# A change to a kernel

A Trainium2 kernel in Tile. Each change is traced through the code before it is run; then its result is given, and at the end why.

## The inputs

From the reference program:

~~~python
D_MODEL = 1024
BATCH = 1
SEQ = 1024
DEPTH = 1
N_MEM = 256
Q_BLOCK = 128
RMS_EPS = 1e-6
NEG_INF = -1e30
ROPE_THETA = 10000.0
POS_OFFSET_MAX = 1024
DIFF_HEADS = 8
DIFF_HALF_DIM = 32
DIFF_V_DIM = 2 * DIFF_HALF_DIM
DIFF_QK_WIDTH = DIFF_HEADS * 2 * DIFF_HALF_DIM
DIFF_WIDTH = DIFF_HEADS * DIFF_V_DIM
MLA_HEADS = 8
MLA_Q_RANK = 256
MLA_KV_RANK = 128
MLA_NOPE_DIM = 64
MLA_ROPE_DIM = 32
MLA_QK_DIM = MLA_NOPE_DIM + MLA_ROPE_DIM
MLA_V_DIM = 64
MLA_WIDTH = MLA_HEADS * MLA_V_DIM
MIX_WIDTH = DIFF_WIDTH + MLA_WIDTH
IN_SPLITS = (DIFF_QK_WIDTH,
             2 * DIFF_QK_WIDTH,
             2 * DIFF_QK_WIDTH + DIFF_WIDTH,
             2 * DIFF_QK_WIDTH + DIFF_WIDTH + MLA_Q_RANK,
             2 * DIFF_QK_WIDTH + DIFF_WIDTH + MLA_Q_RANK + MLA_KV_RANK)
IN_PROJ_WIDTH = IN_SPLITS[-1] + MLA_ROPE_DIM
MEM_HEADS = 4
MEM_HEAD_DIM = 128
MEM_WIDTH = MEM_HEADS * MEM_HEAD_DIM
N_GROUPS = 4
EXPERTS_PER_GROUP = 8
N_EXPERTS = N_GROUPS * EXPERTS_PER_GROUP
def setup_inputs(seed=0):
    out = dict(first_inputs(seed))
    for name, value in second_inputs(seed + 1).items():
        if name != "x":
            out[name + "_2"] = value
    return out
def setup_inputs(seed=0):
    import zlib
    import numpy as np
    out = dict(_drawn_inputs(seed))
    spreads = {}
    factors = {'diff_lambda_k2': 7.369,
     'norm_cross_g': 5.804,
     'norm_mem_g': 4.333,
     'b_group_router': 11.488,
     'b_expert_router': 3.342,
     'fox_q_gain_2': 7.179,
     'fox_k_gain_2': 8.0,
     'mlstm_i_bias_2': 200.0,
     'mlstm_h_gain_2': 4.057,
     'swa_q_gain_2': 8.0,
     'swa_k_gain_2': 8.0,
     'swa_sinks_2': 200.0,
     'rel_bias_2': 3.206}
    for name, (base, spread) in spreads.items():
        noise = np.random.default_rng([zlib.crc32(name.encode()), seed]).standard_normal(out[name].shape)
        drawn = base * np.exp(spread * noise) if base else spread * noise
        out[name] = jnp.asarray(drawn.astype(out[name].dtype))
    for name, factor in factors.items():
        out[name] = (out[name] * factor).astype(out[name].dtype)
    return out
~~~

## The kernel

This version passes the check below. Parts that the changes do not touch are left out, as marked.

~~~python
import math
from fractions import Fraction
from contextlib import ExitStack
import numpy as np
import concourse.bass as bass
import concourse.tile as tile
from concourse import mybir
from concourse._compat import with_exitstack
F32 = mybir.dt.float32
F32R = mybir.dt.float32r
I32 = mybir.dt.int32
U32 = mybir.dt.uint32
# ... lines 13 to 15 left out
PSUM = bass.MemoryType.PSUM
DRAM = bass.MemoryType.DRAM
P = 128
S = 1024
# ... lines 20 to 33 left out
def _gain_cols():
    col = 0
    for name, width in (
        ("norm_mix_g", 8), ("norm_cross_g", 8), ("norm_mem_g", 8), ("norm_ffn_g", 8),
        ("norm_final_g", 8), ("attn_norm_2", 8), ("ffn_norm_2", 8), ("mla_out_g", 4),
        ("mla_q_norm_g", 2), ("mla_kv_norm_g", 1), ("diff_out_g", 1), ("fox_q_gain_2", 1),
# ... lines 40 to 46 left out
class K:
    def __init__(self, ctx, tc, a, out):
        self.ctx, self.tc, self.nc, self.a, self.out = ctx, tc, tc.nc, a, out
        self.n = 0
        self.dbg = lambda *s: None
        ep = ctx.enter_context
        self.cp = ep(tc.tile_pool(name="cp", bufs=1))
        self.wp = ep(tc.tile_pool(name="wp", bufs=2))
        self.dp = ep(tc.tile_pool(name="dram", bufs=1, space=DRAM))
        self.pp = ep(tc.tile_pool(name="pp", bufs=2, space=PSUM))
    mark = staticmethod(lambda s: None)
    def nm(self, s):
        self.n += 1
        return f"{s}_{self.n}"
# ... lines 61 to 67 stand in the diff
        (eng or self.nc.vector).tensor_tensor(out, x, h.bitcast(F32), op=OP.subtract)
    def load_w(self, src, kc, f):
        nc = self.nc
        out = []
        for c0 in range(0, kc, 4):
            n = min(4, kc - c0)
            raw = self.t(self.wp, [P, 4, P], tag="wraw", bufs=3)[:, :n, :f]
            nc.sync.dma_start(raw, src[c0 * P:(c0 + n) * P, :].rearrange("(c p) f -> p c f", p=P))
            h = self.t(self.wp, [P, 4, P], F32R, tag="whi", bufs=4)[:, :n, :f]
            self.hi(h, raw)
            l = self.t(self.wp, [P, 4, P], F32R, tag="wlo", bufs=4)[:, :n, :f]
            self.lo(l, raw, h, nc.gpsimd)
# ... lines 80 to 87 left out
    def consts(self):
        nc, a, cp = self.nc, self.a, self.cp
        c = self.c = {}
        for name, shape in (("ident", [P, P]), ("ones", [P, P]), ("halves", [P, 2]), ("tri", [P, P]),
                            ("cmask", [P, P]), ("nmask", [P, P]), ("part", [P, 2]), ("stri", [P, P]), ("iota", [P, P]), ("desc", [P, 8]),
                            ("m128", [P, 7]), ("tok", [P, NB]), ("gains", [P, NGAIN])):
            c[name] = self.t(cp, shape, tag=name)
# ... lines 95 to 101 left out
    def rstd(self, pool, ss, scale, extra=1.0, eps=EPS, den=None):
        V = self.nc.vector
        n = ss.shape[1]
        v, r, t = (self.t(pool, [P, n], tag=f"rs{x}{n}", bufs=2) for x in "vrt")
        if den is None:
            V.tensor_scalar(v, ss, scale, eps, op0=OP.mult, op1=OP.add)
        else:
            V.scalar_tensor_tensor(t, den, eps, den, op0=OP.mult, op1=OP.mult)
            V.scalar_tensor_tensor(v, ss, scale, t, op0=OP.mult, op1=OP.add)
        V.tensor_scalar(r.bitcast(I32), v.bitcast(I32), -0.5, float(0x5f3759df), op0=OP.mult, op1=OP.add)
# ... lines 112 to 116 left out
    def sums(self, sq, cols, tag):
        k = cols.shape[1]
        nb = sq.shape[1] // P
# ... lines 120 to 123 left out
    def rows(self, r, tag):
        n = r.shape[1]
# ... lines 126 to 129 left out
    def norm_part(self, pool, xs, gain, t0, w, hh, hl, half=512, sqb=3, tag="T"):
# ... lines 131 to 141 left out
        for c in range(nch):
# ... lines 143 to 147 left out
            self.hi(hh[c][:, sl], y)
            self.lo(hl[c][:, sl], y, hh[c][:, sl], nc.gpsimd if c % 2 else nc.vector)
    def proj_t(self, w, hh, hl, m, ntok, sink):
        kc = len(hh)
        for t0 in range(0, ntok, 512):
# ... lines 153 to 156 left out
    def split_scaled(self, th, tl, x, c):
        c = float(np.float32(c))
        self.nc.scalar.activation(th, x, AF.Copy, scale=c)
        self.nc.vector.scalar_tensor_tensor(tl, x, c, th.bitcast(F32), op0=OP.mult, op1=OP.subtract)
    def split_sink(self, th, tl):
        def f(ps, t0, n):
            self.hi(th[:, t0:t0 + n], ps)
            self.lo(tl[:, t0:t0 + n], ps, th[:, t0:t0 + n])
        return f
    def first(self):
# ... lines 167 to 169 left out
        self.mix = [self.dp.tile([P, S], F32, name=f"mix{j}") for j in range(4)]
        self.lat = self.dp.tile([448, S], F32, name="lat")
        self.mq, self.mk = (self.dp.tile([2, 8, 96, S], F32, name=n) for n in ("mq", "mk"))
        self.mv = self.dp.tile([P, NB, 8, P], F32, name="mv")
        with ExitStack() as aes:
# ... lines 175 to 177 left out
            with tc.tile_pool(name="xp1", bufs=2) as xp:
# ... lines 179 to 183 left out
                        xs.append(x)
                    self.norm_part(xp, xs, "norm_mix_g", 0, 512, *([y[:, t0:t0 + 512] for y in z] for z in (hh, hl)))
            sp = des.enter_context(tc.tile_pool(name="dsp", bufs=1, side="right"))
            ap = aes.enter_context(tc.tile_pool(name="dap", bufs=2))
            pos = self.positions(ap)
            d = []
            def proj(j):
                self.mark("proj1")
                d.append(self.diff_proj(j, hh, hl, sp))
            def attn(j):
# ... lines 194 to 210 stand in the diff
            self.xs = [self.x[:, c] for c in range(8)]
            mes = ExitStack()
            mop = mes.enter_context(tc.tile_pool(name="mlao", bufs=1, side="right"))
            mo = [self.t(mop, [P, S], tag=f"mo{c}") for c in range(4)]
            for j in range(4):
                self.mark(f"mla{j}")
                self.mla_pair(ap, j, mo[j])
            self.mark("mem")
            self.mem_kv()
            self.mark("wout1")
            self.out_first()
            self.dbg("mo", mo)
            tp = mes.enter_context(tc.tile_pool(name="outt", bufs=1, side="right"))
            self.mark("wout2")
            mn = [self.mla_norm(tp, mo, 0)]
        with tc.tile_pool(name="outn", bufs=1) as np_:
            self.out_second(mn[0], 0)
            mn.append(self.mla_norm(tp, mo, 512, np_))
            self.out_second(mn[1], 512)
        mes.close()
    def positions(self, pool):
        nc, a = self.nc, self.a
        posi = self.t(pool, [P, S], I32, tag="dist", bufs=2)
        nc.sync.dma_start(posi, a["positions"].partition_broadcast(P))
        posk = self.t(pool, [P, S], tag="posk", bufs=1)
        nc.vector.tensor_copy(posk, posi)
        pqi = self.t(pool, [P, NB], I32, tag="pqi", bufs=1)
        nc.sync.dma_start(pqi, a["positions"].rearrange("o (b p) -> p (o b)", p=P))
        npq = self.t(pool, [P, NB], tag="npq", bufs=1)
        nc.vector.tensor_copy(npq, pqi)
        nc.vector.tensor_scalar(npq, npq, -1.0, None, op0=OP.mult)
        return posk, npq
    def mla_norm(self, tp, mo, t0, pool=None):
        mh, ml = ([self.t(pool or tp, [P, 512], F32R, tag=f"{n}{c}", bufs=1) for c in range(4)] for n in ("mlh", "mll"))
        self.norm_part(tp, [m[:, t0:t0 + 512] for m in mo], "mla_out_g", 0, 512, mh, ml, sqb=2)
        return mh, ml
    def out_first(self):
        nc, tc, a = self.nc, self.tc, self.a
        with tc.tile_pool(name="mxp", bufs=1, side="right") as mp:
            mh, ml = ([self.t(mp, [P, S], F32R, tag=f"{n}{c}") for c in range(4)] for n in ("mh", "ml"))
            for c in range(4):
                y = self.t(mp, [P, S], tag="my", bufs=1)
                nc.sync.dma_start(y, self.mix[c])
                self.hi(mh[c], y)
                self.lo(ml[c], y, mh[c], nc.gpsimd)
            for c in range(8):
                nc.sync.dma_start(self.xs[c], a["xT"][c * P:(c + 1) * P, :])
                w = self.load_w(a["w_out"][0:512, c * P:(c + 1) * P], 4, P)
                def sink(ps, t0, n):
                    nc.vector.tensor_tensor(self.xs[c][:, t0:t0 + n], ps, self.xs[c][:, t0:t0 + n], op=OP.add)
                self.proj_t(w, mh, ml, P, S, sink)
    def out_second(self, mn, t0):
        nc, a = self.nc, self.a
        for c in range(8):
            w = self.load_w(a["w_out"][512:1024, c * P:(c + 1) * P], 4, P)
            ps = self.ps()
            self.mm3(ps, [(w[i], (mn[0][i], mn[1][i])) for i in range(4)])
            nc.vector.tensor_tensor(self.xs[c][:, t0:t0 + 512], ps, self.xs[c][:, t0:t0 + 512], op=OP.add)
    def lam_const(self):
# ... lines 270 to 273 left out
        nc.vector.tensor_tensor(pr[:, 0:1], g[0:32, col:col + 1], g[0:32, col + 1:col + 2], op=OP.mult)
        nc.vector.tensor_tensor(pr[:, 1:2], g[0:32, col + 2:col + 3], g[0:32, col + 3:col + 4], op=OP.mult)
        ps = self.ps()[:, :2]
        nc.tensor.matmul(ps, self.c["ones"][0:32, :], pr, start=True, stop=True)
        e = self.t(cp, [P, 2], tag="lame")
        nc.scalar.activation(e, ps, AF.Exp)
        lam = self.t(cp, [P, 1], tag="lamc")
        nc.vector.scalar_tensor_tensor(lam, e[:, 1:2], 0.6 - 0.8, e[:, 0:1], op0=OP.add, op1=OP.subtract)
        return lam
    def latents(self, hh, hl, sp):
        nc, a = self.nc, self.a
        for f0, f in ((0, P), (P, P), (2 * P, P), (3 * P, 64)):
            w = self.load_w(a["w_lat"][:, f0:f0 + f], 8, f)
            def sink(ps, t0, n):
                y = self.t(sp, [P, 512], tag="lat", bufs=2)
                nc.scalar.copy(y[:f, :n], ps)
                nc.sync.dma_start(self.lat[f0:f0 + f, t0:t0 + n], y[:f, :n])
            self.proj_t(w, hh, hl, f, S, sink)
    def diff_proj(self, j, hh, hl, sp):
        nc, a = self.nc, self.a
        w = self.load_w(a["w_in"][:, 1024 + j * P:1024 + (j + 1) * P], 8, P)
        v = self.value_steps(w, hh, hl, sp, ("vt", 1))
        next(v)
        out = []
        for nmq, off in (("q", 0), ("k", 512)):
            w = self.load_w(a["w_in"][:, off + j * P:off + (j + 1) * P], 8, P)
            d = self.dp.tile([4, P, S], F32, name=self.nm("ds"))
            def sink(ps, t0, n):
                th, tl = (self.t(sp, [P, 512], F32R, tag=t, bufs=3) for t in ("qkh", "qkl"))
                if nmq == "q":
                    for h in range(2):
                        r = slice(64 * h, 64 * h + 64)
                        self.split_scaled(th[r], tl[r], ps[r], -(32 ** -0.5) * 2.0 ** (2 * j + h + 1))
                else:
                    self.hi(th, ps)
                    self.lo(tl, ps, th)
                for r, src in enumerate((th, tl, th, tl) if nmq == "q" else (th, th, tl, tl)):
                    nc.sync.dma_start(d[:, 32 * r:32 * r + 32, t0:t0 + n], src.bitcast(F32))
            self.proj_t(w, hh, hl, P, S, sink)
            out.append(d)
            if nmq == "q":
                vd = next(v)
        return out + [vd]
    def diff_pair(self, sp, j, d, pos, lam):
        nc, V = self.nc, self.nc.vector
        posk, npq = pos
        qd, kd, vd = d
        opair = self.t(sp, [P, S], tag="opair", bufs=1)
        den = self.row_sums(sp)
        for h in range(2):
            slope = 2.0 ** -(2 * j + h + 1)
            stk = []
            for m in range(2):
                for n, x in (("q", qd), ("k", kd)):
                    s = self.t(sp, [P, S], F32R, tag=f"s{n}{m}", bufs=2)
                    nc.sync.dma_start(s.bitcast(F32), x[2 * h + m])
                    stk.append(s)
            vs = self.head_values(sp, vd, h)
            for g in range(4):
                pth, ptl = self.pt_chunks(sp, 2 * g + 2, 2)
                for i in range(2):
                    qb = 2 * g + i
                    nk = (qb + 1) * P
                    dist = self.t(sp, [P, S], tag="dist", bufs=2)
                    nc.scalar.activation(dist[:, :nk], posk[:, :nk], AF.Abs, bias=npq[:, qb:qb + 1])
                    nc.gpsimd.tensor_tensor(dist[:, qb * P:nk], dist[:, qb * P:nk], self.c["cmask"], op=OP.add)
                    st = self.t(sp, [P, 4], tag="st", bufs=6)
                    pr = []
                    for m in range(2):
                        sps = self.ps("S", (P, S), 2)
                        for k0 in range(0, nk, 512):
                            kn = min(512, nk - k0)
                            nc.tensor.matmul(sps[:, k0:k0 + kn], stk[2 * m][:, qb * P:(qb + 1) * P], stk[2 * m + 1][:, k0:k0 + kn], start=True, stop=True)
                        p = self.t(sp, [P, S], tag="p", bufs=4)
                        V.tensor_tensor_reduce(p[:, :nk], sps[:, :nk], dist[:, :nk], slope, 3e38, OP.add, OP.min, st[:, m:m + 1])
                        nc.scalar.activation(p[:, :nk], p[:, :nk], AF.Exp, scale=-1.0, bias=st[:, m:m + 1], accum_out=(den[:, qb, h:h + 1], st[:, 2:3])[m])
                        pr.append(p)
                    V.reciprocal(st[:, 3:4], st[:, 2:3])
                    V.scalar_tensor_tensor(st[:, 3:4], st[:, 3:4], den[:, qb, h:h + 1], lam, op0=OP.mult, op1=OP.mult)
                    V.scalar_tensor_tensor(pr[0][:, :nk], pr[1][:, :nk], st[:, 3:4], pr[0][:, :nk], op0=OP.mult, op1=OP.add)
                    self.transp(pr[0], nk, pth, ptl, i * P)
                self.pv(vs, pth, ptl, 2 * g + 2, opair[64 * h:64 * h + 64, g * 256:(g + 1) * 256], sp)
        self.head_norm(opair, "diff_out_g", sp, 1.0 - 0.2, den.rearrange("p b h -> p (b h)"), tags=("p", 4))
        nc.sync.dma_start(self.mix[j], opair)
    def rope_tables(self, pool, tp):
        nc, a, V = self.nc, self.a, self.nc.vector
        pi = self.t(tp, [P, NB], I32, tag="ra")
        nc.sync.dma_start(pi, a["positions"].rearrange("o (b p) -> p (o b)", p=P))
        pf = self.t(tp, [P, NB], tag="rf")
        V.tensor_copy(pf, pi)
        fr = self.t(tp, [P, 32], tag="rfr")
        nc.sync.dma_start(fr, a["rope"])
        ang, n, nh = (self.t(tp, [P, NB, 32], tag=t) for t in ("rb", "rc", "rd"))
        V.tensor_tensor(ang, pf[:, :, None].to_broadcast([P, NB, 32]), fr[:, None, :].to_broadcast([P, NB, 32]), op=OP.mult)
        big, bigger = 1.5 * 2.0 ** 23, 1.5 * 2.0 ** 34
        def less(m, c):
            V.scalar_tensor_tensor(ang, m, -c, ang, op0=OP.mult, op1=OP.add)
# ... lines 371 to 400 left out
    def mla_proj(self, tp):
# ... lines 402 to 405 left out
        lat = []
        for c in range(3):
            x = self.t(tp, [P, S], tag=f"lat{c}")
            nc.sync.dma_start(x, self.lat[c * P:(c + 1) * P, :])
            lat.append(x)
        for t0 in range(0, S, 512):
            self.norm_part(tp, lat[2:], "mla_kv_norm_g", t0, 512, [ckh], [ckl], sqb=2, tag="mm")
            self.norm_part(tp, lat[:2], "mla_q_norm_g", t0, 512, cqh, cql, sqb=2, tag="mm")
        def to_dram(dst, rows, th, tl):
            for i, x in enumerate((th, tl)):
                nc.sync.dma_start(dst[i], x[rows].bitcast(F32))
        def pair(w, sh, sl, dst, j, scale):
            th, tl = (self.t(tp, [P, S], F32R, tag=n) for n in ("mth", "mtl"))
            def sink(ps, t0, n):
                self.split_scaled(th[:, t0:t0 + n], tl[:, t0:t0 + n], ps, scale)
            self.proj_t(w, sh, sl, P, S, sink if scale != 1.0 else self.split_sink(th, tl))
            to_dram(dst[:, 2 * j:2 * j + 2, 0:64], slice(0, P), th, tl)
# ... lines 423 to 427 left out
        for tt in range(NB):
# ... lines 429 to 431 left out
            vs = self.t(tp, [P, 8, 2, 64], F32R, tag="mvs", bufs=2)
            src = ps.rearrange("p (h d) -> p h d", d=64)
            self.hi(vs[:, :, 0], src)
            self.lo(vs[:, :, 1], src, vs[:, :, 0])
            nc.sync.dma_start(self.mv[:, tt], vs.rearrange("p h a d -> p h (a d)").bitcast(F32))
        cos, sin = self.rope_tables(tp, tp)
        kp, ks = (self.t(tp, [32, S], tag=f"lat{i}") for i in range(2))
        nc.sync.dma_start(kp, self.lat[384:416, :])
        nc.sync.dma_start(ks, self.lat[416:448, :])
# ... lines 441 to 443 left out
        th, tl = (self.t(tp, [P, S], F32R, tag=n) for n in ("mth", "mtl"))
        self.hi(th[0:32], kp)
        self.lo(tl[0:32], kp, th[0:32])
        for n in range(8):
            to_dram(self.mk[:, n, 64:96], slice(0, 32), th, tl)
        for g in range(2):
# ... lines 450 to 458 left out
            th, tl = (self.t(tp, [P, S], F32R, tag=n) for n in ("mth", "mtl"))
            self.split_scaled(th, tl, y, sc)
            to_dram(self.mq[:, 4 * g:4 * g + 4, 64:96], slice(0, P), th, tl)
# ... lines 462 to 464 left out
    def mla_pair(self, sp, j, dst):
        nc, c, V = self.nc, self.c, self.nc.vector
        den = self.row_sums(sp)
        for h in range(2):
# ... lines 469 to 473 left out
                    nc.sync.dma_start(s.bitcast(F32), x[i, n])
                    stk.append(s)
            qh, ql, kh, kl = stk
            vs = self.head_values(sp, self.mv, n)
            def scores(sps, qb, k0, kn):
                q = slice(qb * P, qb * P + P)
                last = k0 + kn == (qb + 1) * P
                o = sps[:, k0:k0 + kn]
                nc.tensor.matmul(o, qh[:, q], kh[:, k0:k0 + kn], start=True, stop=False)
                nc.tensor.matmul(o, qh[:, q], kl[:, k0:k0 + kn], start=False, stop=False)
                nc.tensor.matmul(o, ql[:, q], kh[:, k0:k0 + kn], start=False, stop=not last)
                if last:
                    nc.tensor.matmul(sps[:, qb * P:k0 + kn], c["identr"], c["nmaskr"], start=False, stop=True)
            self.attend(sp, scores, lambda sps, qb, nk: self.softmax_rows(sp, sps, nk, den[:, qb, h:h + 1], 4), vs, dst[64 * h:64 * h + 64], 2)
        self.head_scale(sp, dst, den.rearrange("p b h -> p (b h)"), ("p", 4))
    def mem_kv(self):
        nc, tc, a = self.nc, self.tc, self.a
        self.ck = self.dp.tile([2, 4, P, 256], F32, name="ckd")
        self.cv = self.dp.tile([2, 2, P, 512], F32, name="cvd")
        with tc.tile_pool(name="memp", bufs=1, side="right") as mp:
            mh, ml = ([self.t(mp, [P, 256], F32R, tag=f"{n}{c}") for c in range(8)] for n in ("mh", "ml"))
            ms = []
            for c in range(8):
                m = self.t(mp, [P, 256], tag=f"m{c}")
                nc.sync.dma_start(m, a["memT"][c * P:(c + 1) * P, :])
                ms.append(m)
            self.norm_part(mp, ms, "norm_mem_g", 0, 256, mh, ml, half=256, tag="mm")
            def store(dst, ps, n):
                th, tl = (self.t(mp, [P, 512], F32R, tag=t)[:, :n] for t in ("cth", "ctl"))
                self.hi(th, ps)
                self.lo(tl, ps, th)
                for i, x in enumerate((th, tl)):
                    nc.sync.dma_start(dst[i], x.bitcast(F32))
            for h in range(4):
                w = self.load_w(a["w_mem_kv"][:, h * P:(h + 1) * P], 8, P)
                self.proj_t(w, mh, ml, P, 256, lambda ps, t0, n: store(self.ck[:, h], ps, n))
            pv = [self.ps(), self.ps()]
            for c in range(8):
                wh, wl = self.load_wide(a["w_mem_kv"][c * P:(c + 1) * P, 512:1024])
                for i in range(2):
                    sl = slice(i * P, i * P + P)
                    for n, (l, r) in enumerate(((mh[c], wh), (mh[c], wl), (ml[c], wh))):
                        nc.tensor.matmul(pv[i], l[:, sl], r, start=(c == 0 and n == 0), stop=(c == 7 and n == 2))
            for i in range(2):
                store(self.cv[:, i], pv[i], 512)
    def cross(self):
        self.mark("crossq")
        nc, tc, a, c = self.nc, self.tc, self.a, self.c
        with ExitStack() as es:
# ... lines 523 to 530 left out
            with tc.tile_pool(name="chp", bufs=1, side="right") as hp:
# ... lines 532 to 539 left out
            for t0 in range(0, S, 512):
# ... lines 541 to 543 left out
                for g in range(2):
                    pth, ptl = self.pt_chunks(sp, 8, 4)
                    for i in range(2):
                        qs = slice((2 * g + i) * P, (2 * g + i + 1) * P)
                        sps = self.ps("S", (P, S), 2)
                        for h in range(4):
                            self.mm3(sps[:, h * 256:(h + 1) * 256], [((qh[h][:, qs], ql[h][:, qs]), (kh[h], kl[h]))])
# ... lines 551 to 553 left out
                        nc.vector.tensor_reduce(st[:, 0:4], sps.rearrange("p (h k) -> p h k", h=4), axis=AX.X, op=OP.max, negate=True)
                        for h in range(4):
                            sl = slice(h * 256, (h + 1) * 256)
                            nc.scalar.activation(p[:, sl], sps[:, sl], AF.Exp, bias=st[:, h:h + 1], accum_out=st[:, 4 + h:5 + h])
                        nc.vector.reciprocal(st[:, 8:12], st[:, 4:8])
                        nc.gpsimd.tensor_tensor(p4, p4, st[:, 8:12, None].to_broadcast([P, 4, 256]), op=OP.mult)
                        self.transp(p, S, pth, ptl, i * P)
                    for h in range(4):
                        o = self.ps("T")[:, :256]
                        for kb in range(2):
                            v = slice(h * P, h * P + P)
                            i = 2 * h + kb
                            for n, (l, r) in enumerate(((vh[kb], pth), (vl[kb], pth), (vh[kb], ptl))):
                                nc.tensor.matmul(o, l[:, v], r[i // 4][:, i % 4], start=(kb == 0 and n == 0), stop=(kb == 1 and n == 2))
                        qs = slice(g * 256, (g + 1) * 256)
                        self.hi(oh[h][:, qs], o)
                        self.lo(ol[h][:, qs], o, oh[h][:, qs])
# ... lines 571 to 599 left out
    def route(self, pool, rp, lg):
# ... lines 601 to 614 left out
        den = self.t(rp, [P, NB, 1], tag="den")
        V.tensor_tensor(den, pk[0], pk[1], op=OP.add)
        V.reciprocal(den, den)
        wt = self.t(rp, [P, NB, 2], tag="wt")
        wm = self.t(pool, [P, NB, 2], tag="wm")
        for k in range(2):
            V.tensor_tensor(wt[:, :, k:k + 1], pk[k], den, op=OP.mult)
            V.tensor_tensor(wt[:, :, k:k + 1], wt[:, :, k:k + 1], gg, op=OP.mult)
        of = [self.t(rp, [P, NB, 4, 8], tag=f"of{k}") for k in range(2)]
# ... lines 624 to 662 left out
        oei = self.t(pool, [P, 17], I32, tag="oei")
        V.tensor_copy(oei, oe)
        sloti = self.t(pool, [P, 2, NB], I32, tag="sloti")
        toks = self.ps()[:, :64]
        tmp = self.t(rp, [P, NB, 32], tag="rtmp")
        ge7 = self.t(rp, [P, NB, 7], tag="ge7")
        col = [self.t(rp, [P, NB], tag=f"rc{i}") for i in range(6)]
        for k in range(2):
            pk_, blk, pm, e, b, t = col
            V.tensor_tensor(tmp, fl[k], pos, op=OP.mult)
            V.tensor_reduce(pk_, tmp, axis=AX.X, op=OP.add)
            V.tensor_tensor(tmp, fl[k], beg[:, None, :].to_broadcast([P, NB, 32]), op=OP.mult)
            V.tensor_reduce(b, tmp, axis=AX.X, op=OP.add)
# ... lines 676 to 696 left out
        tix = self.t(pool, [P, 48], I32, tag="tix")
# ... lines 698 to 701 left out
    def expert(self, ep, idx, wgu, wd, hrow):
# ... lines 703 to 706 left out
        for q in range(2):
            tp = self.ps("T")
# ... lines 709 to 717 left out
        tp = self.ps("T")
# ... lines 719 to 723 left out
        yp = self.ps("S", (P, S), 2)
# ... lines 725 to 729 left out
    def moe(self):
# ... lines 731 to 735 left out
        with ExitStack() as es:
            wpool = es.enter_context(tc.tile_pool(name="moew", bufs=3))
            with tc.tile_pool(name="moeh", bufs=1) as hp:
# ... lines 739 to 757 left out
                for tt in range(NB):
                    row = self.t(hp, [P, D], tag="row", bufs=2)
                    for q in range(2):
                        tp = self.ps("T")
# ... lines 762 to 765 left out
            ep = es.enter_context(tc.tile_pool(name="moee", bufs=2))
# ... lines 767 to 780 left out
            with tc.For_i(0, n, 1) as ob:
# ... lines 782 to 787 left out
                ix = self.t(ep, [P, 1], I32, tag="ovix", bufs=2)
# ... lines 789 to 800 left out
    def combine_norm(self, tp, hh, hl):
# ... lines 802 to 810 left out
        for t0 in range(0, S, 512):
# ... lines 812 to 817 left out
            for i in range(4):
# ... lines 819 to 827 left out
                for q in range(2):
                    ps = self.ps("T")
# ... lines 830 to 845 left out
            r = self.rows(self.rstd(tp, t, 1.0 / D, eps=EPS * EPS), "T")
            sl = slice(t0, t0 + 512)
            for n in range(8):
                y = self.t(tp, [P, 512], tag="ny", bufs=3)
                V.scalar_tensor_tensor(y, self.xs[n][:, sl], g12[:, n:n + 1], r, op0=OP.mult, op1=OP.mult)
                self.hi(hh[n][:, sl], y)
                self.lo(hl[n][:, sl], y, hh[n][:, sl], nc.gpsimd if n % 2 else V)
        for t0, s1 in zip((0, 512), first):
            r = self.rows(self.rstd(tp, s1, 1.0 / D), "T")
            for n in range(8):
                y = self.t(tp, [P, 512], tag="xd", bufs=3)
                V.scalar_tensor_tensor(y, self.xs[n][:, t0:t0 + 512], self.g("norm_final_g", n), r, op0=OP.mult, op1=OP.mult)
                nc.sync.dma_start(self.xd[n * P:(n + 1) * P, t0:t0 + 512], y)
    def attend(self, sp, scores, probs, vs, dst, bufs=3):
        for g in range(4):
            pth, ptl = self.pt_chunks(sp, 2 * g + 2, bufs)
            for i in range(2):
                qb = 2 * g + i
                nk = (qb + 1) * P
                sps = self.ps("S", (P, S), 2)
                for k0 in range(0, nk, 512):
                    scores(sps, qb, k0, min(512, nk - k0))
                self.transp(probs(sps, qb, nk), nk, pth, ptl, i * P)
            self.pv(vs, pth, ptl, 2 * g + 2, dst[:, g * 256:(g + 1) * 256], sp)
    def pt_chunks(self, sp, nkb, bufs=3):
        n = (nkb + 3) // 4
        return tuple([self.t(sp, [P, 4, 256], F32R, tag=tag, bufs=bufs) for _ in range(n)] for tag in ("pth", "ptl"))
    def load_wide(self, src):
        nc = self.nc
        f = src.shape[1]
        raw = self.t(self.wp, [P, 512], tag="wraw", bufs=3)[:, :f]
        nc.sync.dma_start(raw, src)
        h = self.t(self.wp, [P, 512], F32R, tag="whi", bufs=4)[:, :f]
        self.hi(h, raw)
        l = self.t(self.wp, [P, 512], F32R, tag="wlo", bufs=4)[:, :f]
        self.lo(l, raw, h, nc.gpsimd)
        return h, l
    def transp(self, p, nk, pth, ptl, off):
        nc = self.nc
        nkb = nk // P
        for k0 in range(0, nkb, 4):
            kn = min(4, nkb - k0)
            tp = self.ps("T")
            for i in range(kn):
                nc.tensor.transpose(tp[:, i * P:(i + 1) * P], p[:, (k0 + i) * P:(k0 + i + 1) * P], self.c["ident"])
            src = tp[:, :kn * P].rearrange("p (k q) -> p k q", q=P)
            h, l = (x[k0 // 4][:, :kn, off:off + P] for x in (pth, ptl))
            self.hi(h, src)
            self.lo(l, src, h)
    def pv(self, vs, pth, ptl, nkb, dst, pool):
        nc = self.nc
        o = self.ps("T")
        for pt in (pth, ptl):
            for kb in range(nkb):
                q0 = P if kb == nkb - 1 else 0
                nc.tensor.matmul(o[:, q0:256], vs[:, kb], pt[kb // 4][:, kb % 4, q0:256], start=(pt is pth and kb == 0), stop=(pt is ptl and kb == nkb - 1))
        tmp = self.t(pool, [64, 512], tag="otmp", bufs=1)[:, :256]
        nc.scalar.copy(tmp, o[64:128, :256])
        nc.vector.tensor_tensor(dst, o[0:64, :256], tmp, op=OP.add)
    def head_rows(self, y, r, tag):
        self.nc.vector.tensor_copy(y.rearrange("p (b d) -> p b d", d=64), r[:, :, None].to_broadcast([P, 2 * NB, 64]))
        yield
        for t0 in range(0, S, 512):
            ps = self.ps(tag)
            for b in range(4):
                self.nc.tensor.transpose(ps[:, b * P:(b + 1) * P], y[:, t0 + b * P:t0 + (b + 1) * P], self.c["ident"])
            yield slice(t0, t0 + 512), ps
    def head_scale(self, pool, opair, den, tags):
        r = self.t(pool, [P, 2 * NB], tag="hsr", bufs=2)
        self.nc.vector.reciprocal(r, den)
        rows = self.head_rows(self.t(pool, [P, S], tag=tags[0], bufs=tags[1]), r, "T")
        next(rows)
        for sl, ps in rows:
            self.nc.vector.tensor_tensor(opair[:, sl], opair[:, sl], ps, op=OP.mult)
    def head_norm(self, opair, gain, pool, extra, den, gi=0, tags=("hsq", 1)):
        for _ in self.norm_steps(opair, gain, pool, extra, den, gi, "T", tags):
            pass
    def norm_steps(self, y, gain, pool, extra, den=None, gi=0, tag="mm", tags=("hsq", 1)):
# ... lines 924 to 926 left out
        r = self.rstd(pool, self.sums(sq, self.c["halves"], tag), 1.0 / 64, extra, den=den)
# ... lines 928 to 937 left out
    def second_mix(self):
# ... lines 939 to 943 left out
        with ExitStack() as es:
# ... lines 945 to 948 left out
            with tc.tile_pool(name="h2t", bufs=2) as tp:
# ... lines 950 to 1011 left out
            for j in range(4):
# ... lines 1013 to 1016 left out
                if j % 2 == 0:
                    ks = self.head_keys(ap, kd, j // 2)
                    vs = self.head_values(ap, vd, j // 2)
                self.swa(ap, j, qd[j], ks, vs, bd, sink)
# ... lines 1021 to 1028 left out
    def value_steps(self, w, hh, hl, sp, tag):
        nc = self.nc
        d = self.dp.tile([P, NB, 2, P], F32, name=self.nm("vd"))
# ... lines 1032 to 1034 left out
        for t0 in range(0, S, 512):
            vs = self.t(sp, [P, 4, 2, 2, 64], F32R, tag="vs", bufs=1)
# ... lines 1037 to 1040 left out
            for h in range(2):
                dst = vs[:, :, h]
                self.hi(dst[:, :, 0], tv[:, :, h])
                self.lo(dst[:, :, 1], tv[:, :, h], dst[:, :, 0])
            nc.sync.dma_start(d[:, t0 // P:t0 // P + 4].rearrange("p t h e -> p (t h e)"), vs.rearrange("p t h a e -> p (t h a e)").bitcast(F32))
        yield d
    def head_values(self, pool, vd, h):
        vs = self.t(pool, [P, NB, P], F32R, tag="hvs", bufs=2)
        self.nc.sync.dma_start(vs.bitcast(F32), vd[:, :, h])
        return vs
    def qk_steps(self, name, j, hh, hl, sp, gain, scale):
# ... lines 1052 to 1058 left out
        d = self.dp.tile([2, P, S], F32, name=self.nm("qkd"))
        for t0 in range(0, S, 512):
            th, tl = (self.t(sp, [P, 512], F32R, tag=t, bufs=2) for t in ("qkh", "qkl"))
            x = f[:, t0:t0 + 512]
            if scale == 1.0:
                self.hi(th, x)
                self.lo(tl, x, th)
            else:
                self.split_scaled(th, tl, x, scale)
            nc.sync.dma_start(d[0, :, t0:t0 + 512], th.bitcast(F32))
            nc.sync.dma_start(d[1, :, t0:t0 + 512], tl.bitcast(F32))
# ... lines 1070 to 1080 left out
    def row_bcast(self, dst, cols):
        nc = self.nc
        for q in range(2):
            ps = self.ps("T")
            for i in range(4):
                tt = 4 * q + i
                c = cols[:, tt] if len(cols.shape) == 3 else cols[:, tt:tt + 1].to_broadcast([P, P])
                nc.tensor.matmul(ps[:, i * P:(i + 1) * P], c, self.c["ident"], start=True, stop=True)
            nc.scalar.copy(dst[:, q * 512:(q + 1) * 512], ps)
    def small_cols(self, hh, hl, qp, sp):
# ... lines 1091 to 1097 left out
        zp = self.ps("T")
# ... lines 1099 to 1116 left out
    def running_sums(self, qp, ls):
        nc, c = self.nc, self.c
        V = nc.vector
        pt = self.ps("T")
# ... lines 1121 to 1132 left out
    def fox_decay(self, ap, sp, cs):
        nc, c = self.nc, self.c
        cb = self.t(ap, [P, S], tag="opair", bufs=1)
# ... lines 1136 to 1140 left out
        self.hi(ck, cb)
        self.lo(cl, cb, ck)
# ... lines 1143 to 1145 left out
    def fox(self, sp, j, d, ck):
        nc, c = self.nc, self.c
        qd, kd, vd = d
        opair = self.t(sp, [P, S], tag="opair", bufs=1)
        den = self.row_sums(sp)
        for h in range(2):
# ... lines 1152 to 1154 left out
            vs = self.head_values(sp, vd, h)
            def scores(sps, qb, k0, kn):
                last = k0 + kn == (qb + 1) * P
                o = sps[:, k0:k0 + kn]
                self.stack_scores(o, qs[:, qb * P:(qb + 1) * P], ks, k0, kn, last=False)
                nc.tensor.matmul(o, c["nonesr"][r], ck[r, k0:k0 + kn], start=False, stop=not last)
                if last:
                    nc.tensor.matmul(sps[:, qb * P:k0 + kn], c["identr"], c["nmaskr"], start=False, stop=True)
            self.attend(sp, scores, lambda sps, qb, nk: self.softmax_rows(sp, sps, nk, den[:, qb, h:h + 1], 3), vs, opair[64 * h:64 * h + 64])
        self.head_scale(sp, opair, den.rearrange("p b h -> p (b h)"), ("p", 3))
        nc.sync.dma_start(self.yd[j * P:(j + 1) * P, :], opair)
    def softmax_rows(self, sp, sps, nk, den, bufs):
        nc = self.nc
        st = self.t(sp, [P, 4], tag="st", bufs=6)
        p = self.t(sp, [P, S], tag="p", bufs=bufs)
        nc.vector.tensor_reduce(st[:, 0:1], sps[:, :nk], axis=AX.X, op=OP.max, negate=True)
        nc.scalar.activation(p[:, :nk], sps[:, :nk], AF.Exp, bias=st[:, 0:1], accum_out=den)
        return p
# ... lines 1173 to 1185 left out
    def mlstm(self, sp, j, d, cols, cs):
# ... lines 1187 to 1190 left out
        opair = self.t(sp, [P, S], tag="opair", bufs=1)
        den = self.row_sums(sp)
        for h in range(2):
            n = 2 * j + h
            qs, ks = self.head_stack(sp, qd, h, (0, 1), "hq"), self.head_keys(sp, kd, h)
            vs = self.head_values(sp, vd, h)
# ... lines 1197 to 1203 left out
            def scores(sps, qb, k0, kn):
                self.stack_scores(sps[:, k0:k0 + kn], qs[:, qb * P:(qb + 1) * P], ks, k0, kn)
            def probs(sps, qb, nk):
                gd = self.t(sp, [P, P], tag="gd", bufs=2)
                ng = gmx[:, qb, n:n + 1]
                fl = floor[:, qb, n:n + 1]
                V.tensor_tensor_reduce(gd, gb[:, nk - P:nk], c["nmask"], 1.0, bm[:, qb:qb + 1], OP.add, OP.max, ng)
                V.tensor_tensor(fl, ng, cs[:, qb, 8 + n:9 + n], op=OP.add)
# ... lines 1212 to 1215 left out
                if qb:
                    nc.scalar.activation(p[:, :nk - P], gb[:, :nk - P], AF.Exp, bias=ng)
                nc.scalar.activation(p[:, nk - P:nk], gd, AF.Exp, bias=ng)
                V.tensor_tensor_reduce(p[:, :nk], sps[:, :nk], p[:, :nk], 1.0, 0.0, OP.mult, OP.add, st[:, 0:1])
                V.scalar_tensor_tensor(st[:, 1:2], st[:, 0:1], -1.0, st[:, 0:1], op0=OP.mult, op1=OP.max)
                V.tensor_tensor(den[:, qb, h:h + 1], st[:, 1:2], fl, op=OP.max)
                return p
            self.attend(sp, scores, probs, vs, opair[64 * h:64 * h + 64])
        self.head_norm(opair, "mlstm_h_gain_2", sp, 1.0, den.rearrange("p b h -> p (b h)"), gi=j, tags=("p", 3))
        og = self.t(sp, [P, S], tag="p", bufs=3)
        nc.sync.dma_start(og, self.md[j * P:(j + 1) * P, :])
        V.tensor_tensor(opair, opair, og, op=OP.mult)
        nc.sync.dma_start(self.yd[512 + j * P:512 + (j + 1) * P, :], opair)
    def swa_bias(self, ap, sp):
# ... lines 1230 to 1232 left out
        oh = self.t(sp, [32, 384], tag="vs", bufs=1)
        nc.sync.dma_start(oh, a["t5"])
        sm = self.t(sp, [P, 512], tag="qkh", bufs=2)[:, :384]
# ... lines 1236 to 1251 left out
    def swa(self, sp, j, qd, ks, vs, bd, sinks):
# ... lines 1253 to 1255 left out
        opair = self.t(sp, [P, S], tag="opair", bufs=1)
        den = self.row_sums(sp)
        for h in range(2):
# ... lines 1259 to 1262 left out
            for g in range(2):
                pth, ptl = (self.t(sp, [P, 4, 256], F32R, tag=t, bufs=3).rearrange("p k (x q) -> p (k x) q", q=P) for t in ("pth", "ptl"))
                i0 = 7 * g
                sps = self.ps("S", (P, S), 2)
# ... lines 1267 to 1269 left out
                for i in range(4):
                    qb = 4 * g + i
                    k0 = max(0, qb - 1) * P
                    nk = (qb + 1) * P - k0
                    o = slice(256 * (i + 1) - nk, 256 * (i + 1))
                    at.append((qb, k0 // P, o))
                    self.stack_scores(sps[:, o], q[:, qb * P:(qb + 1) * P], ks, k0, nk)
                    V.tensor_tensor_reduce(p[:, o], sps[:, o], bias[:, 256 - nk:], 1.0, nsink[:, n:n + 1], OP.add, OP.min, st[:, i:i + 1])
                    nc.scalar.activation(p[:, o], p[:, o], AF.Exp, scale=-1.0, bias=st[:, i:i + 1], accum_out=st[:, 4 + i:5 + i])
                nc.scalar.activation(st[:, 8:12], st[:, 0:4], AF.Exp, bias=sink1[:, n:n + 1])
                V.tensor_tensor(den[:, 4 * g:4 * g + 4, h], st[:, 4:8], st[:, 8:12], op=OP.add)
                for i in range(0, 4, 2):
                    tp = self.ps("T")
                    m, first = 0, None
                    for qb, kb, o in at[i:i + 2]:
                        for c0 in range(o.start, o.stop, P):
                            if first is None:
                                first = qb + kb - i0
# ... lines 1288 to 1290 left out
                    self.hi(pth[:, first:first + m], src)
                    self.lo(ptl[:, first:first + m], src, pth[:, first:first + m])
                self.band_pv(vs, pth, ptl, 4 * g, i0, opair[64 * h:64 * h + 64], sp)
        self.head_scale(sp, opair, den.rearrange("p b h -> p (b h)"), ("p", 3))
        nc.sync.dma_start(self.yd[768 + j * P:768 + (j + 1) * P, :], opair)
    def band_pv(self, vs, pth, ptl, q0, i0, dst, pool):
        nc = self.nc
        o = self.ps("T")
        order = [b for b in (q0, q0 + 2, q0 - 1, q0 + 1, q0 + 3) if b >= 0]
        for i, b in enumerate(order):
            lo, hi = max(b, q0), min(b + 2, q0 + 4)
            cols, src = slice((lo - q0) * P, (hi - q0) * P), slice(lo + b - i0, hi + b - i0)
            for m, pt in enumerate((pth, ptl)):
                nc.tensor.matmul(o[:, cols], vs[:, b], pt[:, src].rearrange("p k q -> p (k q)"), start=(i == 0 and m == 0), stop=(i == len(order) - 1 and m == 1))
        tmp = self.t(pool, [64, 512], tag="otmp", bufs=1)
        nc.scalar.copy(tmp, o[64:128])
        nc.vector.tensor_tensor(dst[:, q0 * P:(q0 + 4) * P], o[0:64], tmp, op=OP.add)
# ... lines 1308 to 1325 left out
    def gate_halves(self, units, hh, hl, sp, halves=(0, 512)):
# ... lines 1327 to 1337 left out
    def merge(self):
# ... lines 1339 to 1343 left out
        tp = tes.enter_context(tc.tile_pool(name="fft", bufs=1, side="right"))
        mp = mes.enter_context(tc.tile_pool(name="mgp", bufs=1, side="right"))
# ... lines 1346 to 1351 left out
        def gated(t0):
            hs = slice(t0, t0 + 512)
            yh, yl = ([self.t(yp, [P, 512], F32R, tag=f"{n}{i}") for i in range(10)] for n in ("yh", "yl"))
            mh, ml = ([self.t(mp, [P, 512], F32R, tag=f"{n}{i}") for i in range(8)] for n in ("mh", "ml"))
            for i in range(10):
                y = self.t(sp, [P, 512], tag="yr", bufs=2)
                nc.sync.dma_start(y, self.yd[i * P:(i + 1) * P, hs])
                self.hi(yh[i], y)
                self.lo(yl[i], y, yh[i])
            for i in range(8):
# ... lines 1362 to 1371 left out
                self.hi(mh[i], g[:, 0])
                self.lo(ml[i], g[:, 0], mh[i], nc.gpsimd)
            return mh, ml
        def product(t0, mh, ml):
            hs = slice(t0, t0 + 512)
            for i in range(8):
                x = self.t(mp, [P, 512], tag="xr", bufs=2)
# ... lines 1379 to 1381 left out
                self.mm3(ps, [(w[c], (mh[c], ml[c])) for c in range(8)])
# ... lines 1383 to 1385 left out
        sp = yes.enter_context(tc.tile_pool(name="mys", bufs=1))
# ... lines 1387 to 1396 left out
        sp = ep(tc.tile_pool(name="ffs", bufs=2))
# ... lines 1398 to 1412 left out
    def ff_in(self, sp, f0, n, act, fh, halves):
        nc, a = self.nc, self.a
        for i in range(n):
# ... lines 1416 to 1424 left out
            for t0 in halves:
# ... lines 1426 to 1430 left out
                self.hi(act[0][i][:, sl], g)
                self.lo(act[1][i][:, sl], g, act[0][i][:, sl])
# ... lines 1433 to 1442 left out
def layout(inp):
# ... lines 1444 to 1446 left out
    o["xT"] = ct(f["x"][0].T)
    o["memT"] = ct(f["mem"][0].T)
    o["positions"] = ct(f["positions"])
    o["w_in"] = ct(f["w_in"][0])
    lat = f["w_in"][0][:, 1536:1952]
    o["w_lat"] = ct(np.concatenate([lat, lat[:, 400:416], lat[:, 384:400]], axis=1))
# ... lines 1453 to 1465 left out
    for name in ("norm_mix_g", "norm_cross_g", "norm_mem_g", "norm_ffn_g", "norm_final_g", "attn_norm_2",
                 "ffn_norm_2", "mla_out_g", "mla_q_norm_g", "mla_kv_norm_g", "mlstm_h_gain_2"):
        v = f[name].reshape(-1)
        put(name, v.reshape(-1, P).T)
    for name in ("diff_out_g", "fox_q_gain_2", "fox_k_gain_2", "swa_q_gain_2", "swa_k_gain_2"):
# ... lines 1471 to 1516 left out
def kernel(**inputs):
# ... lines 1518 to 1521 left out
    a = {n: nc.dram_tensor(n, v.shape, mybir.dt.from_np(v.dtype), kind="ExternalInput").ap() for n, v in arrays.items()}
# ... lines 1523 to 1526 left out
    return np.ascontiguousarray(r.results[0]["outT"].T)[None]
~~~

## The check

Each version is built for the chip and then run in the instruction-level simulator with its race detector on. The run must end, and the outputs must be finite and agree with the reference within bounds. A version can fail by a data race, a semaphore race, a deadlock, NaN or inf, wrong values, a read of memory that it has not written, or a refusal by the build. The simulator fills memory that was never written with NaN and refuses most reads of bytes that still belong to an earlier tile. Tile gives a tile its slot at its first write; tiles of one tag take their slots in the order in which the code first writes them, while other ready work may be reordered; a deadlock over slots is found when the kernel is built.

## Change 1, to the kernel above

~~~diff
--- before.py
+++ after.py
@@ -61,7 +61,7 @@
     def t(self, pool, shape, dt=F32, tag=None, bufs=None):
         return pool.tile(shape, dt, name=self.nm(tag), tag=tag, bufs=bufs)
     def ps(self, tag="mm", shape=(P, 512), bufs=None):
-        return self.pp.tile(list(shape), F32, name=self.nm(tag), tag=tag, bufs=2)
+        return self.pp.tile(list(shape), F32, name=self.nm(tag), tag=tag, bufs={"mm":1,"T":3,"S":2}[tag])
     def hi(self, out, x):
         self.nc.scalar.copy(out, x)
     def lo(self, out, x, h, eng=None):
@@ -194,17 +194,17 @@
                 self.mark(f"diff{j}")
                 self.diff_pair(ap, j, d[j], pos, lam)
             proj(0)
+            attn(0)
             proj(1)
-            attn(0)
             proj(2)
+            attn(1)
             proj(3)
             self.latents(hh, hl, sp)
             des.close()
-            attn(1)
+            attn(2)
             with tc.tile_pool(name="mlad", bufs=1, side="right") as mp:
                 self.mark("mlapre")
                 self.mla_proj(mp)
-            attn(2)
             attn(3)
             self.xes = ExitStack()
             self.x = self.t(self.xes.enter_context(tc.tile_pool(name="xp", bufs=1, side="right")), [P, 8, S], tag="x")
~~~

### Trace

1. The diff, in order.
   - `ps`: every PSUM tile had `bufs=2`. Now "mm" has 1 slot, "T" has 3 and "S" has 2. The `bufs` argument is still ignored.
   - `first`, first part: `attn(0)` moves ahead of `proj(1)`, and `attn(1)` goes between `proj(2)` and `proj(3)`. This touches pools dsp and dap and DRAM tiles ds and vd.
   - `first`, second part: `attn(2)` now runs before the `mlad` pool opens, and `attn(3)` stays after it.

2. PSUM space. "mm" and "T" tiles are [128, 512] fp32, 2 KiB, one bank each. "S" is [128, 1024] fp32, 4 KiB, two banks. Before: 2 + 2 + 4 = 8 banks. After: 1 + 3 + 4 = 8. The Trainium skill's PSUM page gives 8 banks per partition, so it fits exactly. The printed calls pass only "mm", "T" or "S", or forward a tag with those values, so the dictionary lookup finds a key.

3. Moved calls. Does `attn(0)` read anything `proj(1)` makes? `diff_pair(ap, j, d[j], pos, lam)` takes `d[0]`, appended by `proj(0)`. `attn(1)` needs `d[1]`, from `proj(1)`; `attn(2)` needs `d[2]`, appended before `des.close()`. `pos` is made before them all. Each list index exists at its use. The q, k and v data sit in separately named DRAM tiles, so closing dsp leaves them intact. `mix[j]` is written by `attn(j)` and first read in `out_first`, after all four. This part closes.

4. Space for the moved calls. `attn` draws from dap, open throughout this stretch, with the same tags for every j. The order alters no pool size; `mlad` opens after dsp closes, as before.

5. "mm" with one slot, simple users. In `out_second`, `ps = self.ps()` gets its matmuls and then its `tensor_tensor` read, and the next c takes a new tile. In `out_first` and `latents` each projection tile goes to its sink; the body of `proj_t` is left out. `lam_const` uses one tile, read by the Exp. For the users whose lines are printed, the earlier tile's last reader precedes the next tile's first write.

6. "T" with three slots only adds room. "S" keeps two. `transp` reads each "T" tile before `pv` needs another.

7. Two "mm" tiles at once: `pv = [self.ps(), self.ps()]` in `mem_kv`. The loop is over c = 0..7, then i = 0..1, then three products, into `pv[i]`.
   - c=0, i=0: `pv[0]` is first written with start, and takes the only "mm" slot.
   - c=0, i=1: `pv[1]` is first written and needs a slot. The slot frees only after the last access to `pv[0]`.
   - That access is in `store(self.cv[:, 0], pv[0], 512)`, whose `hi` and `lo` read the tile after its c=7 product with stop.
   In code order `pv[1]` at c=0 waits for work that stands after it.

8. Can reordering save it by running all of `pv[0]`'s products first? Those need `wh` and `wl` for c = 0..7. `load_wide` allocates "whi" and "wlo" with `bufs=4`. The matmuls of `pv[1]` at c=0 read `wh` and `wl` of c=0, so those stay held until `pv[1]` has its slot. The same holds for c=1, 2 and 3. With nothing else live under these tags, c = 0..3 fill all four slots. The "whi" tile of c=4 then needs c=0's slot, which needs `pv[1]`'s c=0 matmul, which needs `pv[0]` released, which needs `pv[0]`'s c=7 product, which needs weights beyond c=4. The cycle closes whatever the order of ready work.

9. Other pairs, briefly. `toks = self.ps()[:, :64]` in `route` holds an "mm" tile across later code, partly left out, so nothing is claimed there. `value_steps` spans a `yield` with lines left out; nothing is claimed there either. In the middle trip of `mem_kv`'s head loop (h=2), the `proj_t` sink reads its tile in `store` before the next h, with ntok 256 giving one tile per head.

10. Weighing. The reorder and the bank total hold up. The single "mm" slot against the two interleaved accumulators in `mem_kv` gives a circular wait that neither issue order nor the four weight slots can break. It is met while slots are assigned at build, before any values exist. The forecast is a deadlock reported by the build.

Verdict before the run: it deadlocks (chance of passing: 3 in 100).

### Result

The version deadlocked.

~~~text
DeadlockException: Deadlock detected!
Tile whi_1788_7042 (needed by I-7043, InstTensorCopy from kernel.py::66) is waiting for a slot of tag 'whi' of pool 'wp' (bufs=4); all of that tag's slots are held by whi_1776_6994, whi_1779_7006, whi_1782_7018, whi_1785_7030.
Tile mm_1774_6991 (needed by I-7001, InstMatmult from kernel.py::516) is waiting for a slot of tag 'mm' of pool 'pp' (bufs=1); all of that tag's slots are held by mm_1773_6990.
Tile wraw_1796_7076 (needed by I-7077, InstDMACopy from kernel.py::877) is waiting for a slot of tag 'wraw' of pool 'wp' (bufs=3); all of that tag's slots are held by wraw_1787_7040, wraw_1790_7052, wraw_1793_7064.
If the tiles on a line above must be live at the same time, raise bufs= for their tag or give some of them another tag.
  line 1524, in kernel: with tile.TileContext(nc, schedule_with_timeline_sim=True) as tc:
~~~

## Trying a fix

Steps 7 and 8 found it: `mm_1774_6991` is `pv[1]`, `mm_1773_6990` is `pv[0]`, and the four `whi` holders are c=0..3, blocking `whi_1788_7042` for c=4. The `wraw` line is the queue behind. `toks` also holds "mm" across code, so both move to "T".

~~~diff
--- before.py
+++ after.py
@@ -508,5 +508,5 @@
                 w = self.load_w(a["w_mem_kv"][:, h * P:(h + 1) * P], 8, P)
                 self.proj_t(w, mh, ml, P, 256, lambda ps, t0, n: store(self.ck[:, h], ps, n))
-            pv = [self.ps(), self.ps()]
+            pv = [self.ps("T"), self.ps("T")]
             for c in range(8):
                 wh, wl = self.load_wide(a["w_mem_kv"][c * P:(c + 1) * P, 512:1024])
@@ -664,5 +664,5 @@
         V.tensor_copy(oei, oe)
         sloti = self.t(pool, [P, 2, NB], I32, tag="sloti")
-        toks = self.ps()[:, :64]
+        toks = self.ps("T")[:, :64]
         tmp = self.t(rp, [P, NB, 32], tag="rtmp")
         ge7 = self.t(rp, [P, NB, 7], tag="ge7")
~~~

Both accumulators fit the three "T" slots, so each c's products run and free its weights. Earlier "T" tiles drain without needing `pv`. With `toks` in "T", one "mm" and two "T" slots remain beside it, exactly as before the change. The bank total stays 8. The remaining risk is a left-out helper that keeps two dependent "mm" tiles live, which the first deadlock would have hidden; a pass is more likely. Chance of passing: 80 in 100.

The patched version passed the check.

The run confirms that the patched version builds and passes in the simulator; it was not run on a chip. The patch cures the fault for the check and keeps the one "mm" slot and the moved `attn` calls. While both accumulators are live, it leaves one "T" slot for other work. The `toks` hunk guesses at left-out lines, and no run tested it alone, so its need is not proven.

## Why change 1 failed

The rule comes from the code and the message: tiles of one tag that must be live at once need as many slots. Before the change, `bufs=2` gave `pv[0]` and `pv[1]` in `mem_kv` a bank each, so every c's weights could be released. The three "T" slots now do the same, and "mm" 1, "T" 3 and "S" 2 of two banks still make 8.

On a chip. The build stops while the instructions are being ordered, so no program exists and nothing reaches a chip.

The trace in hindsight. The forecast was right. Step 7 decided it by finding the two interleaved accumulators, and step 8 showed why running ahead with `pv[0]` stops at c=4. Step 8 left the three "wraw" slots out of its cycle; the message adds that tag as a further waiter, not as the cause. Steps 5 and 9 left `proj_t`, `route` and `value_steps` open because lines are left out. The first build stopped in `mem_kv` and cleared nothing later. The patched version passes, so one "mm" slot is enough for the users left on that tag, and the reordered `attn` calls of step 3 hold up to the end. Step 9 and the text of the fix say that `toks` holds an "mm" tile across later code; that is not shown, because a tile takes its slot at its first write and that write is in left-out lines. Whether `toks` could have stayed in "mm" is not settled.

To carry over. When a change lowers the slot count of a shared PSUM tag, find every place where, in code order, a tile of that tag is first written before an earlier one is last used, such as accumulators interleaved in one loop, and compare the number live at once with the new count. Where it is larger, ask whether the earlier tile's last use can run before the later tile's first write; if it cannot, the build deadlocks.
